# A change to a kernel

A Trainium2 kernel in raw Bass. Each change is traced through the code before it is run; then its result is given, and at the end why.

## The inputs

From the reference program:

~~~python
D_MODEL = 1024
BATCH = 1
SEQ = 256
DEPTH = 2
HEAD_DIM = 64
ROPE_THETA = 10000.0
NORM_EPS = 1e-6
NEG = -1e30
BRANCH_W = D_MODEL // 2
N_BRANCH = 4
NSA_HEADS = BRANCH_W // HEAD_DIM
NSA_KV = 2
NSA_R = NSA_HEADS // NSA_KV
CMP_LEN = 32
CMP_STRIDE = 16
CMP_HIDDEN = 256
SEL_LEN = 64
SEL_TOPK = 16
NSA_WINDOW = 512
SEL_Q_CHUNK = 32
FORCE_BONUS = 1e3
SWA_HEADS = BRANCH_W // HEAD_DIM
SWA_KV = 2
SWA_R = SWA_HEADS // SWA_KV
SWA_WINDOW = 128
Q_BLOCK = 128
CONV_CH = BRANCH_W
CONV_WIDTH = 31
POOL_CH = BRANCH_W
POOL_WINDOWS = (2, 4, 8, 16)
POOL_GROUPS = 4
POOL_GROUP_CH = POOL_CH // POOL_GROUPS
D_FF = ((8 * D_MODEL // 3) + 127) // 128 * 128
FFN_CONV_WIDTH = 3
IN_SIZES = (
    NSA_HEADS * HEAD_DIM,
    3 * 2 * NSA_KV * HEAD_DIM,
    3 * NSA_HEADS,
    SWA_HEADS * HEAD_DIM,
    2 * SWA_KV * HEAD_DIM,
    2 * CONV_CH,
    POOL_CH,
)
IN_COLS = sum(IN_SIZES)
DEPTH_2 = 1
CTX_LEN = 256
GRID_W = 64
SSD_HEADS = 16
SSD_HEAD_DIM = 64
SSD_GROUPS = 2
OFF_Z = 0
def setup_inputs(seed=0):
    out = dict(first_inputs(seed))
    for name, value in second_inputs(seed + 1).items():
        if name != "x":
            out[name + "_2"] = value
    return out
def setup_inputs(seed=0):
    import zlib
    import numpy as np
    out = dict(_drawn_inputs(seed))
    spreads = {}
    factors = {'swa_sinks': 4.641,
     'conv_b': 4.104,
     'conv_ln_b': 8.0,
     'ffn_conv_b': 4.75,
     'ctx_2': 8.0,
     'c_ctx_2': 7.734,
     'b_mod_2': 7.028,
     'conv_b_2': 8.0,
     'a_log_2': 3.998,
     'd_skip_2': 64.0,
     'ssd_norm_g_2': 28.351,
     'q_norm_g_2': 8.0,
     'k_norm_g_2': 8.0,
     'ln1_b_2': 2.768,
     'b_rg_2': 37.259,
     'b_re_2': 64.0,
     'ln2_b_2': 2.76}
    for name, (base, spread) in spreads.items():
        noise = np.random.default_rng([zlib.crc32(name.encode()), seed]).standard_normal(out[name].shape)
        drawn = base * np.exp(spread * noise) if base else spread * noise
        out[name] = jnp.asarray(drawn.astype(out[name].dtype))
    for name, factor in factors.items():
        out[name] = (out[name] * factor).astype(out[name].dtype)
    return out
~~~

## The kernel

This version passes the check below. Parts that the changes do not touch are left out, as marked.

~~~python
from contextlib import ExitStack
import numpy as np
import concourse.bass as bass
import concourse.mybir as mybir
F32 = mybir.dt.float32
F32R = mybir.dt.float32r
ALU = mybir.AluOpType
ACT = mybir.ActivationFunctionType
AX_X = mybir.AxisListType.X
P = 128
T = 256
TT = T // P
D = 1024
KD = D // P
# ... lines 15 to 18 left out
EPS = 1e-6
# ... lines 20 to 23 left out
TAPS = 31
# ... lines 25 to 84 left out
class Jobs:
    def __init__(self, psum, filled, drained, region=REGION, ring=4):
        self.psum, self.filled, self.drained, self.region, self.ring = psum, filled, drained, region, ring
        self.jobs, self.turn, self.sum, self.next = {}, {}, {}, 0
    def plan(self, name, region=None, drains=1):
        if region is None:
            region, self.next = f"a{self.next % self.ring}", self.next + 1
        before, turn = self.sum.get(region, 0), self.turn.get(region, 0)
        self.jobs[name] = (region, turn + 1, before, before + drains)
        self.turn[region], self.sum[region] = turn + 1, before + drains
    def out(self, name):
        at, width = self.region[self.jobs[name][0]]
        return self.psum[:, at:at + width]
    def claim(self, pe, name):
        region, _, before, _ = self.jobs[name]
# ... lines 100 to 103 left out
    def wait_filled(self, eng, name):
        region, turn, _, _ = self.jobs[name]
        eng.wait_ge(self.filled[region], turn)
    def drain(self, ins, name):
        ins.then_inc(self.drained[self.jobs[name][0]], 1)
    def wait_drained(self, eng, name):
        region, _, _, after = self.jobs[name]
        eng.wait_ge(self.drained[region], after)
class Signal:
    def __init__(self, sem):
        self.sem, self.n = sem, 0
    def up(self, ins):
        self.n += 1
        ins.then_inc(self.sem, 1)
    def here(self, eng, less=0):
        if self.n - less > 0:
            eng.wait_ge(self.sem, self.n - less)
# ... lines 121 to 136 left out
FIRST_C, FIRST_BA, FIRST_BG, FIRST_GATE, FIRST_UP, FIRST_WO, FIRST_FFN, FIRST_DOWN = 8, 10, 12, 14, 30, 38, 42, 64
# ... lines 138 to 140 left out
def plan_layer(jobs):
# ... lines 142 to 164 left out
    jobs.before_rounds = {r: jobs.sum.get(r, 0) for r in ("a2", "a3")}
# ... lines 166 to 174 left out
        if i == 0:
            jobs.plan("kc", "a0", drains=3)
    for i in range(2):
# ... lines 178 to 195 stand in the diff
    for c in range(2):
        for t in range(TT):
            jobs.plan(("wo", c, t), ("s0", "s1", "t", "u")[2 * t + c])
# ... lines 199 to 203 left out
    for i, r in zip(range(3, MOD_STEPS), ("s0", "s1", "t")):
        jobs.plan(("mod", i), r)
        jobs.plan(("modT", i), r)
# ... lines 207 to 213 stand in the diff
    drained = {r: sems(f"drained_{r}") for r in REGION}
    jobs = Jobs(psum, filled, drained)
    plan_layer(jobs)
# ... lines 217 to 224 left out
    conv_done = sems("conv_done")
    stat_ready = sems("stat_ready")
    lnstd_ready = sems("lnstd_ready")
# ... lines 228 to 230 left out
    cmp_p = sems("cmp_p")
# ... lines 232 to 237 left out
    ob_hi, ob_lo = sems("ob_hi"), sems("ob_lo")
# ... lines 239 to 263 left out
    ln_tm = pt_flat[:, 0:1024].rearrange("p (t c) -> p t c", t=2)
# ... lines 265 to 273 left out
    mixT, bglu, cpad, acc, tmp, mixS = (mem[k] for k in ("mixT", "bglu", "cpad", "acc", "tmp", "mixS"))
    brS = {n: mem["brS"][:, :, i, :, :] for i, n in enumerate((0, 2, 3))}
    brS[1] = mem["br1"]
    cols, rows, const = mem["cols"], mem["rows"], mem["const"]
    def K(name, a=0, b=None):
        at, width = CONST[name]
        return const[:, at + a:at + (width if b is None else b)]
# ... lines 281 to 294 left out
    stats, mv, lnstd = small[:, 104:116].rearrange("p (t s) -> p t s", t=2), small[:, 116:120].rearrange("p (t s) -> p t s", t=2), small[:, 120:122]
# ... lines 296 to 299 left out
    msq = small[:, 184:188]
    csc = mem["csc"]
# ... lines 302 to 315 left out
    def split_hi(act, n):
        before = user_before(n)
        if before is not None:
            c = SPLIT_CHUNKS[before[1]]
            act.wait_ge(used[c % SLOTS], before[0] * (N_LAYER_CHUNKS // SLOTS) + (c // SLOTS + 1))
        c = SPLIT_CHUNKS[n]
        act.wait_ge(landed[c % SLOTS], (l * (N_LAYER_CHUNKS // SLOTS) + (c // SLOTS + 1)) * 16)
        act.activation(hi_of(n), ring[:, c % SLOTS, :], ACT.Copy).then_inc(hi_ready, 1)
    def split_lo(eng, n):
        assert eng is nc.vector or n in POOL_LOWS
        half = slice(0, CH) if n not in POOL_LOWS else slice(CH // 2, CH) if eng is nc.vector else slice(0, CH // 2)
        eng.wait_ge(hi_ready, n + 1)
        eng.tensor_tensor(low_of(n)[:, half], ring[:, SPLIT_CHUNKS[n] % SLOTS, half], hi_of(n)[:, half].bitcast(F32), ALU.subtract)\
           .then_inc(lo_dve if eng is nc.vector else lo_pool, 1)
# ... lines 330 to 345 left out
    def tensor_program(pe):
# ... lines 347 to 352 left out
        def done_with(ins):
            ins.then_inc(used[(state["chunk"] - 1) % SLOTS], 1)
# ... lines 355 to 361 left out
        def transpose4(name, blocks):
            jobs.claim(pe, name)
            out = jobs.out(name)
            for i, b in enumerate(blocks):
                n = b.shape[1]
                mm = pe.transpose(out[0:n, i * P:(i + 1) * P], b, ident)
                if i == 0 and len(blocks) > 1:
                    carry(mm)
            jobs.fill(mm, name)
        def mod_half(i, half):
# ... lines 372 to 374 left out
            chunk = next_chunk().rearrange("p (k n) -> p k n", k=4)
# ... lines 376 to 435 left out
        for part in range(2):
# ... lines 437 to 465 left out
        def hid_half(kv, half):
            chunk = next_chunk().rearrange("p (l h) -> p l h", l=8)
# ... lines 468 to 487 left out
        for kv in range(2):
            for half in range(2):
                hid_half(kv, half)
                if (kv, half) == (1, 1):
# ... lines 492 to 494 left out
                    for t in range(TT):
                        mm = pe.matmul(jobs.out("gaT")[:, 24 * t:24 * t + 24], gaT[:, t * P:(t + 1) * P], K("sel", 0, 24), start=True, stop=True)
# ... lines 497 to 538 left out
        def gate_chunks(n):
            for _ in range(n):
                i = gate_at["n"]
                if i < 16:
                    if i == PAD_GATE:
                        next_chunk()
                        pe.sem_inc(used[(state["chunk"] - 1) % SLOTS], 1)
                    release(blocks_fm(("gate", i)))
                    gate_at["n"] += 1
                    if i in MOD_AFTER_GATE:
                        mod_half(*MOD_AFTER_GATE[i])
# ... lines 550 to 558 stand in the diff
            jobs.wait_drained(pe, ("rkT", t))
            jobs.wait_drained(pe, (("rqT", "rdT")[rq], t))
            for g in range(2):
                jobs.claim(pe, ("S", r, g))
# ... lines 563 to 581 left out
        def values(r):
            a, t = ROUNDS[r]
            v = ATT[a][3]
            name = ("O", max(a, 1), t)
            if a != 1:
# ... lines 587 to 593 stand in the diff
            for g in range(2):
                jobs.wait_drained(pe, ("PT", r, g))
            for kb in range(t + 1):
# ... lines 597 to 604 left out
        for r in range(len(ROUNDS) + 1):
# ... lines 606 to 615 left out
            gate_chunks(1)
            if r == 0:
                cmp_scores()
# ... lines 619 to 633 stand in the diff
                        pe.wait_ge(ob_lo, TT)
                    for name in {0: [("O", 1, 0), ("O", 1, 1)], 3: [("O", 2, 0), ("O", 2, 1)], 2: [("pool", 0), ("pool", 1)],
# ... lines 636 to 641 stand in the diff
                        out, fs = jobs.out(name)[:, b * T:(b + 1) * T], slice((2 * i + b) * P, (2 * i + b + 1) * P)
                        for k in range(4):
                            mm = pe.matmul(out, hi[:, k, fs], brS[n][:, 0, k, :], start=(k == 0), stop=False)
                            if k == 0:
                                carry(mm)
                            pe.matmul(out, hi[:, k, fs], brS[n][:, 1, k, :], start=False, stop=False)
                            mm = pe.matmul(out, lo[:, k, fs], brS[n][:, 0, k, :], start=False, stop=(k == 3))
                    jobs.fill(mm, name)
                release(name)
        for c in range(2):
            for half in range(2):
                hi, lo = (part.rearrange("p (k n) -> p k n", k=4) for part in next_split())
# ... lines 654 to 673 left out
        for j in range(FB):
            hi, lo = (part.rearrange("p (k m) -> p k m", k=KD) for part in next_split())
# ... lines 676 to 693 left out
        for i in range(FB // 2):
            hi, lo = (part.rearrange("p (q n) -> p q n", q=BLOCKS) for part in next_split())
# ... lines 696 to 718 left out
    def scalar_program(act, next_heads):
        order = Signal(a_order)
# ... lines 721 to 739 left out
        def copy_out(name, dst, src=None, scale=1.0, func=ACT.Copy):
            jobs.wait_filled(act, name)
            jobs.drain(act.activation(dst, jobs.out(name) if src is None else src, func, scale=scale), name)
# ... lines 743 to 766 left out
        for t in range(TT):
            copy_out(("qT", t), qTs[:, 0, :, t * P:(t + 1) * P], jobs.out(("qT", t)).rearrange("p (m t) -> p m t", m=4), 0.125)
        split_hi(act, FIRST_BA + 1)
        def ba_out(i):
            copy_out(("ba", i), bglu[:, 2 * i:2 * i + 2, TAPS - 1:TAPS - 1 + T], jobs.out(("ba", i)).rearrange("p (b t) -> p b t", b=2))
        ba_out(0)
        copy_out(("hid", 0), hsum[:, 0, :], jobs.out(("hid", 0))[:, 0:T])
# ... lines 774 to 776 left out
        copy_out(("bg", 0), sg[:, 0, :], func=ACT.Sigmoid)
        copy_out(("hid", 1), hsum[:, 1, :], jobs.out(("hid", 1))[:, 0:T])
        split_hi(act, FIRST_GATE)
        copy_out("gaT", small[:, 0:48], jobs.out("gaT")[:, 0:48], func=ACT.Sigmoid)
        copy_out(("bg", 1), sg[:, 1, :], func=ACT.Sigmoid)
        for t in range(TT):
            copy_out(("rqT", t), qTs[:, 1, :, t * P:(t + 1) * P], jobs.out(("rqT", t)).rearrange("p (m t) -> p m t", m=4), 0.125)
            copy_out(("rdT", t), qTs[:, 2, :, t * P:(t + 1) * P], jobs.out(("rdT", t)).rearrange("p (m t) -> p m t", m=4), 0.125)
        split_hi(act, FIRST_GATE + 1)
        for kv in range(2):
            for ht in range(2):
# ... lines 788 to 792 left out
                copy_out(("hidT", kv), dst, src, func=ACT.Gelu_apprx_tanh)
        gate_at = {"n": 0}
        def gate_out(n):
            for _ in range(n):
                i = gate_at["n"]
                if i < 16:
                    n = BRANCH_ORDER[i // 4]
                    copy_out(("gate", i), gate_of[n][:, i % 4 * 512:(i % 4 + 1) * 512], func=ACT.Sigmoid if n == BRANCH_ORDER[-1] and i > 13 else ACT.Copy)
# ... lines 801 to 812 left out
        def cmp_exps():
            for t in range(TT):
                act.wait_ge(cmp_s, t + 1)
                act.activation(csc[:, t, :], csc[:, t, :], ACT.Exp).then_inc(cmp_e, 1)
        def pool_out():
            for i in range(2):
                jobs.wait_filled(act, ("pool", i))
                for b in range(2):
                    n = 2 * i + b
                    jobs.drain(act.activation(brS[2][:, 0, n, :], jobs.out(("pool", i))[:, b * T:(b + 1) * T], ACT.Copy,
                                              scale=C("pool_s", n, n + 1)), ("pool", i))
        def out_copy(r):
            a, t = ROUNDS[r]
            if a > 0:
                copy_out(("O", a, t), brS[(0, 0, 3)[a]][:, 0, :, t * P:(t + 1) * P], jobs.out(("O", a, t)).rearrange("p (m t) -> p m t", m=4))
        def turned_out(r, g):
# ... lines 829 to 836 stand in the diff
                mod_out(MOD_AFTER_GATE[done][0])
# ... lines 838 to 856 stand in the diff
            g = gate_of[n][:, 0:blocks * 512]
            for i in range(blocks):
                jobs.wait_drained(act, ("gate", 4 * BRANCH_ORDER.index(n) + i))
# ... lines 860 to 862 left out
        gate_out(1)
        gate_hi()
        open_gates(BRANCH_ORDER[2])
# ... lines 866 to 875 stand in the diff
                                          scale=C("ln_g", b, b + 1), bias=C("ln_b", b, b + 1)), ("obT", t))
            jobs.wait_drained(act, ("obT", t))
# ... lines 878 to 884 stand in the diff
            act.activation(mixS[:, 0, 2 * i:2 * i + 2, :], mixT[:, 2 * i:2 * i + 2, :], ACT.Copy).then_inc(mix_hi, 1)
        mix_high(0)
        mix_high(1)
        split_hi(act, FIRST_WO + 1)
# ... lines 889 to 896 left out
        for c in range(2):
            for n in range(FIRST_WO + 2 + 2 * c, FIRST_WO + 4 + 2 * c):
# ... lines 899 to 937 left out
    def vector_program(dve, next_heads):
        order = Signal(v_order)
        conv = Signal(conv_done)
# ... lines 941 to 952 left out
        def low_parts(kind, turn, dst):
            for t in range(TT):
                for c in range(2):
                    dve.wait_ge(h_hi, 4 * turn + 2 * t + c + 1)
                    part = dst[:, :, 4 * c:4 * c + 4, t * P:(t + 1) * P]
                    jobs.drain(dve.tensor_tensor(part[:, 1, :, :], jobs.out((kind, t, c)).rearrange("p (m t) -> p m t", m=4),
                                                 part[:, 0, :, :].bitcast(F32), ALU.subtract), (kind, t, c))
        def mod_in(i):
# ... lines 961 to 963 left out
            jobs.drain(dve.tensor_tensor(mem["modT"][:, bass.ds(at, 4), :], jobs.out(name)[:, 0:8].rearrange("p (b v) -> p b v", v=2),
# ... lines 965 to 1014 left out
        for t in range(TT):
            jobs.wait_filled(dve, ("rkT", t))
            jobs.drain(dve.tensor_copy(rkT[:, :, t * P:(t + 1) * P], jobs.out(("rkT", t))[:, 0:384].rearrange("p (m t) -> p m t", m=3)), ("rkT", t))
        split_lo(dve, FIRST_BA + 1)
        jobs.wait_drained(dve, ("c", 1))
        for g in range(4):
# ... lines 1021 to 1037 left out
            dve.tensor_tensor(out[:, 0:16], out[:, 0:16], cpad[:, g, 16:32], ALU.subtract).then_inc(pooled, 1)
# ... lines 1039 to 1046 left out
        def conv_steps(n):
            for _ in range(n):
                i = conv_at["n"]
                if i >= 4 * TAPS:
                    return
                k, b = divmod(i, 4)
                w = C("conv_w", TAPS * b + k, TAPS * b + k + 1)
                if k == 0:
                    conv.up(dve.tensor_scalar(acc[:, b, :], bglu[:, b, 0:T], w, C("conv_b", b, b + 1), ALU.mult, ALU.add))
                else:
                    conv.here(dve, less=3)
                    conv.up(dve.scalar_tensor_tensor(out=acc[:, b, :], in0=bglu[:, b, k:k + T], scalar=w, in1=acc[:, b, :],
                                                     op0=ALU.mult, op1=ALU.add))
                conv_at["n"] += 1
        def cmp_blocks():
            jobs.wait_filled(dve, "kc")
            for g in range(2):
                jobs.drain(dve.tensor_copy(kblk[64 * g:64 * g + 64, 16 * g:16 * g + CMP_N], jobs.out("kc")[64 * g:64 * g + 64, 0:CMP_N]), "kc")
            jobs.drain(dve.tensor_tensor(vblk[:, :].rearrange("p (h d) -> p h d", h=8), bc(jobs.out("kc")[:, DH:2 * DH].unsqueeze(1), [P, 8, DH]),
                                         bc(K("blk8").unsqueeze(2), [P, 8, DH]), ALU.mult), "kc")
        def pool_low():
            for i in range(2):
                region, _, before, _ = jobs.jobs[("pool", i)]
                dve.wait_ge(drained[region], before + 2)
                for b in range(2):
                    n = 2 * i + b
                    jobs.drain(dve.scalar_tensor_tensor(out=brS[2][:, 1, n, :], in0=jobs.out(("pool", i))[:, b * T:(b + 1) * T],
                                                        scalar=C("pool_s", n, n + 1), in1=brS[2][:, 0, n, :].bitcast(F32),
                                                        op0=ALU.mult, op1=ALU.subtract), ("pool", i))
        def cmp_mask():
            for t in range(TT):
                jobs.wait_filled(dve, ("cs", t))
                s3 = csc[:, t, :].rearrange("p (h n) -> p h n", h=8)
                jobs.drain(dve.tensor_tensor(s3, jobs.out(("cs", t))[:, 0:P].rearrange("p (h n) -> p h n", h=8),
                                             bc(K("cmp_mask", 16 * t, 16 * t + 16).unsqueeze(1), [P, 8, 16]), ALU.add), ("cs", t))
                jobs.wait_drained(dve, ("cs", t))
                order.up(dve.tensor_reduce(cmax[:, t, :], s3, AX_X, ALU.max))
                order.here(dve)
                dve.tensor_tensor(s3, s3, bc(cmax[:, t, :].unsqueeze(2), [P, 8, 16]), ALU.subtract).then_inc(cmp_s, 1)
        def mask(r, g):
# ... lines 1087 to 1091 left out
            m = K("band" if a == 2 else "full_causal", 2 * P - nk, 2 * P)
            s3 = sc_of(r, g)[:, :, 0:nk]
            jobs.drain(dve.tensor_tensor(s3, jobs.out(name).rearrange("p (j k) -> p j k", j=4)[:, :, 0:nk],
# ... lines 1095 to 1103 left out
            order.here(dve)
            order.up(dve.tensor_tensor(nm, nm, sink, ALU.max))
            order.here(dve)
            order.up(dve.tensor_tensor(sinkv[:, g, :], sink, nm, ALU.subtract))
            order.here(dve)
            dve.tensor_scalar(nm, nm, -1.0, None, ALU.mult).then_inc(masked, 1)
        sinks_seen = Signal(tail_sent)
        def weigh(r, g):
# ... lines 1112 to 1114 left out
            if a == 2:
                sinks_seen.n += 1
                sinks_seen.here(dve)
                order.up(dve.tensor_tensor(d, d, sinkv[:, g, :], ALU.add))
                order.here(dve)
            order.up(dve.reciprocal(c, d))
            order.here(dve)
            if a < 2:
                order.up(dve.tensor_tensor(c, c, ga[:, t, 1 + a, :].rearrange("p (j g) -> p j g", g=2)[:, :, g], ALU.mult))
                order.here(dve)
# ... lines 1125 to 1127 left out
        def cmp_weigh():
            for t in range(TT):
                dve.wait_ge(cmp_e, t + 1)
                order.up(dve.tensor_reduce(cden[:, t, :], csc[:, t, :].rearrange("p (h n) -> p h n", h=8), AX_X, ALU.add))
                order.here(dve)
                order.up(dve.reciprocal(ccoef[:, t, :], cden[:, t, :]))
                order.here(dve)
                order.up(dve.scalar_tensor_tensor(out=ccoef[:, t, :], in0=ccoef[:, t, :], scalar=K("cmp_valid", t, t + 1),
                                                  in1=ga[:, t, 0, :], op0=ALU.mult, op1=ALU.mult))
                order.here(dve)
                s3 = csc[:, t, :].rearrange("p (h n) -> p h n", h=8)
                dve.tensor_tensor(s3, s3, bc(ccoef[:, t, :].unsqueeze(2), [P, 8, 16]), ALU.mult).then_inc(cmp_p, 1)
        def out_low(r):
            a, t = ROUNDS[r]
            if a > 0:
                region, _, before, _ = jobs.jobs[("O", a, t)]
                part = brS[(0, 0, 3)[a]][:, :, :, t * P:(t + 1) * P]
                dve.wait_ge(drained[region], before + 1)
                jobs.drain(dve.tensor_tensor(part[:, 1, :, :], jobs.out(("O", a, t)).rearrange("p (m t) -> p m t", m=4),
                                             part[:, 0, :, :].bitcast(F32), ALU.subtract), ("O", a, t))
        for r in range(len(ROUNDS) + 1):
            if r < len(ROUNDS):
                mask(r, 0)
# ... lines 1151 to 1158 stand in the diff
                cmp_blocks()
            if r == 1:
                cmp_weigh()
            if r >= 2:
                out_low(r - 2)
            if r < len(ROUNDS):
                weigh(r, 0)
                weigh(r, 1)
# ... lines 1167 to 1187 stand in the diff
                              ALU.subtract).then_inc(mix_lo, 1)
        k = 0
        for bi, n in enumerate(BRANCH_ORDER):
            dve.wait_ge(gates_ready, bi + 1)
            for i in range(4):
# ... lines 1193 to 1199 left out
                else:
                    if k >= 2:
                        dve.wait_ge(mixed, k - 1)
# ... lines 1203 to 1218 stand in the diff
        mix_low(2)
        mix_low(3)
        split_lo(dve, FIRST_WO + 1)
        def post_gain(kind, c, t):
# ... lines 1223 to 1225 left out
            jobs.drain(dve.tensor_tensor(tm[:, t, cs], jobs.out(name), R["post_mix" if kind == "wo" else "post_ffn"][:, cs], ALU.mult), name)
# ... lines 1227 to 1235 left out
        for c in range(2):
            for n in range(FIRST_WO + 2 + 2 * c, FIRST_WO + 4 + 2 * c):
# ... lines 1238 to 1246 left out
        for j in range(FB):
            u = hq[j % 2][:, (j // 2 % 2) * 512:(j // 2 % 2) * 512 + 512]
            out = jobs.out(("ffn", j))
            for step in (1, 2):
                for b in range(2):
# ... lines 1252 to 1255 left out
                    else:
                        order.here(dve, less=1)
                    ins = dve.scalar_tensor_tensor(out=u[:, b * T + step:(b + 1) * T], in0=out[:, b * T:(b + 1) * T - step], scalar=w,
                                                   in1=u[:, b * T + step:(b + 1) * T], op0=ALU.mult, op1=ALU.add)
                    if step == 2 and b == 1:
                        jobs.drain(ins, ("ffn", j))
# ... lines 1262 to 1275 left out
    def gpsimd_program(pool):
        order = Signal(g_order)
        def chain(ins):
            order.up(ins)
            order.here(pool)
        def pre_roots(turn):
            for t in range(TT):
                pool.wait_ge(squares, 2 * turn + t + 1)
                chain(pool.tensor_scalar(msq[:, t:t + 1], ss[:, t:t + 1], 1.0 / D, EPS, ALU.mult, ALU.add))
                pool.tensor_tensor(rstd[:, t:t + 1], msq[:, t:t + 1], K("mhalf", 0, 1), ALU.pow).then_inc(rstd_ready, 1)
                pool.wait_ge(rstd_ready, 4 * turn + t + 1)
        def post_roots(turn):
            for t in range(TT):
                pool.wait_ge(post_sq, 4 * turn + 3 + t)
                chain(pool.tensor_tensor(msq[:, t:t + 1], ss4[:, t, 0:1], ss4[:, t, 1:2], ALU.add))
                chain(pool.tensor_scalar(msq[:, t:t + 1], msq[:, t:t + 1], 1.0 / D, EPS, ALU.mult, ALU.add))
                pool.tensor_tensor(rstd[:, 2 + t:3 + t], msq[:, t:t + 1], K("mhalf", 0, 1), ALU.pow).then_inc(rstd_ready, 1)
# ... lines 1293 to 1300 left out
        for m in range(4):
            kv = m // 2
            for par in range(2):
                src = cdT[64 * par:64 * par + 64, m, :].rearrange("p (n r) -> p n r", r=16)
                for half in range(2):
                    s = src[:, half:half + CMP_N, :].rearrange("p n (l r) -> p l n r", r=2)[:, :, :, par]
                    ps = C("pos", 16 * kv + 8 * half, 16 * kv + 8 * half + 8)[64 * par:64 * par + 64, :]
                    ins = pool.tensor_tensor(flat[64 * par:64 * par + 64, kv, 8 * half:8 * half + 8, m % 2, :], s,
# ... lines 1309 to 1311 left out
                    else:
                        order.up(ins)
            order.here(pool)
        for n in POOL_LOWS:
            split_lo(pool, n)
            pool.wait_ge(lo_pool, n - POOL_LOWS[0] + 1)
        for t in range(TT):
            pool.wait_ge(stat_ready, t + 1)
            chain(pool.tensor_scalar(msq[:, 2:3], mv[:, t, 1:2], 1.0, EPS, ALU.mult, ALU.add))
            pool.tensor_tensor(lnstd[:, t:t + 1], msq[:, 2:3], K("mhalf", 0, 1), ALU.pow).then_inc(lnstd_ready, 1)
            pool.wait_ge(lnstd_ready, t + 1)
        k = 0
        for n in BRANCH_ORDER[1:]:
            for i in range(4):
                jobs.wait_drained(pool, ("up", n, i))
                if k >= 4:
                    pool.wait_ge(mixed, k - 3)
                dst = mixT[:, 2 * i:2 * i + 2, :].rearrange("p b t -> p (b t)")
                pool.tensor_tensor(dst, dst, tmp[:, k % 2, :], ALU.add).then_inc(mixed, 1)
                k += 1
        post_roots(0)
        pre_roots(1)
        for j in range(FB):
            u = hq[j % 2][:, (j // 2 % 2) * 512:(j // 2 % 2) * 512 + 512]
            pool.wait_ge(gelued, j + 1)
            if j:
# ... lines 1338 to 1342 left out
            pool.tensor_tensor(fT[:, 1, j, :], f32, fT[:, 0, j, :].bitcast(F32), ALU.subtract).then_inc(f_ready, 1)
# ... lines 1344 to 1387 left out
        for half in range(2):
# ... lines 1389 to 1435 left out
        for part, r in zip("GU", expert_regions(e)):
# ... lines 1437 to 1439 left out
MOE_ORDER = [("G", 0), ("U", 0), ("G", 1), ("U", 1), ("D", 0), ("G", 2), ("U", 2), ("D", 1), ("G", 3), ("U", 3), ("D", 2), ("D", 3)]
def block2(nc, mem, ring, landed, used, wts, psum, sems, cols_dram, rows_dram, ctx_dram, out_dram):
# ... lines 1442 to 1444 left out
    jobs = Jobs(psum, filled, drained, region, ring=3)
# ... lines 1446 to 1521 left out
    stats, mv, lstd, lms = small2(24).rearrange("p (t c s) -> p t c s", t=2, c=2), small2(4).rearrange("p (t s) -> p t s", t=2), small2(2), small2(2)
# ... lines 1523 to 1531 left out
    def K(name, a=0, b=None):
        o, width = CONST[name]
        return const[:, o + a:o + (width if b is None else b)]
# ... lines 1535 to 1544 left out
    def wait_expert(eng, step, part, e, what):
# ... lines 1546 to 1554 left out
    def split_hi(act, step, n):
        c = first_moe + n
        act.wait_ge(used[(c - SPLITS) % SLOTS], step * turns + ((c - SPLITS) // SLOTS + 1))
        act.wait_ge(landed[c % SLOTS], step * (turns * 16) + (c // SLOTS + 1) * 16)
        act.activation(split[:, n % SPLITS, 0, :], ring[:, c % SLOTS, :], ACT.Copy).then_inc(hi_ready, 1)
    def split_lo(dve, step, n):
        dve.wait_ge(hi_ready, step * len(MOE_ORDER) + (n + 1))
        dve.tensor_tensor(split[:, n % SPLITS, 1, :], ring[:, (first_moe + n) % SLOTS, :], split[:, n % SPLITS, 0, :].bitcast(F32),
                          ALU.subtract).then_inc(lo_ready, 1)
    with nc.Block() as block:
# ... lines 1565 to 1577 left out
        def _(pe):
# ... lines 1579 to 1588 left out
            def done_with(ins):
                ins.then_inc(used[(state["chunk"] - 1) % SLOTS], 1)
# ... lines 1591 to 1593 left out
            def transpose4(name, blocks, step=P):
                jobs.claim(pe, name)
                out = jobs.out(name)
                for i, b in enumerate(blocks):
                    mm = pe.transpose(out[0:b.shape[1], i * step:i * step + P], b, ident)
                    if i == 0 and len(blocks) > 1:
                        carry(mm)
                jobs.fill(mm, name)
# ... lines 1602 to 1618 left out
            def tokens(kind, tiles, names, halves=(0, 1)):
                for half in halves:
                    chunk = next_chunk().rearrange("p (k n) -> p k n", k=4)
# ... lines 1622 to 1655 left out
            for b in range(DX):
                if b % 2 == 0:
                    chunk = next_chunk().rearrange("p (k m) -> p k m", k=KD)
# ... lines 1659 to 1787 left out
            for i in range(8):
                chunk = next_chunk().rearrange("p (k n) -> p k n", k=2)
# ... lines 1790 to 1811 left out
            pe.sem_inc(used[(state["chunk"] - 1) % SLOTS], 1)
# ... lines 1813 to 1821 left out
            def expert_in(step, n):
                part, e = MOE_ORDER[n]
                hi, lo = (w.rearrange("p (k m) -> p k m", k=KD) for w in parts(step, n))
                wait_expert(pe, step, part, e, "claim")
# ... lines 1826 to 1833 left out
                mm.then_inc(filled[expert_regions(e)["GU".index(part)]], 1)
# ... lines 1835 to 1885 left out
        def _(act):
            order = Signal(a_order)
            def copy_out(name, dst, src=None, scale=1.0, func=ACT.Copy):
                jobs.wait_filled(act, name)
                jobs.drain(act.activation(dst, jobs.out(name) if src is None else src, func, scale=scale), name)
# ... lines 1891 to 1893 left out
            def scale_act(name, dst, block, shift, v):
                jobs.wait_filled(act, name)
                for b in range(4):
# ... lines 1897 to 1900 left out
                    else:
                        jobs.drain(ins, name)
# ... lines 1903 to 1952 left out
            def exps(n):
                for g in range(2):
# ... lines 1955 to 1958 left out
                    jobs.drain(act.activation(p[:, n % 2, g, :], jobs.out(("S", n, g)), ACT.Exp, bias=nm[:, k:k + 1], accum_out=dn[:, k:k + 1]),
# ... lines 1960 to 2050 left out
        def _(dve):
            order = Signal(v_order)
            def chain(ins):
                order.up(ins)
                order.here(dve)
# ... lines 2056 to 2060 left out
            def scale_in(name, dst, block, shift, v):
                jobs.wait_filled(dve, name)
                for b in range(4):
# ... lines 2064 to 2067 left out
                    else:
                        jobs.drain(ins, name)
# ... lines 2070 to 2074 left out
            jobs.drain(dve.tensor_tensor(dtr[:, :, :], jobs.out("dt")[:, 0:128].rearrange("p (i h) -> p i h", i=4),
# ... lines 2076 to 2131 left out
            def taps(b):
# ... lines 2133 to 2135 left out
                for n, k in enumerate((0, 1, 3, 4)):
                    sh = k - 2
                    lo, hi = max(0, -sh), T - max(0, sh)
                    ins = dve.scalar_tensor_tensor(out=dst[:, :, lo:hi], in0=src[:, :, lo + sh:hi + sh], scalar=C("conv_w", 5 * b + k, 5 * b + k + 1),
# ... lines 2140 to 2142 left out
                    else:
                        jobs.drain(ins, ("xbc", b))
# ... lines 2145 to 2151 left out
            jobs.drain(dve.tensor_copy(acs[:, :, :], jobs.out("cum")[:, 0:256].rearrange("p (i h) -> p i h", i=4)), "cum")
            jobs.wait_drained(dve, "cum")
            dve.tensor_tensor(dw[:, :, :], acs[:, :, 32:64], acs[:, :, 0:32], ALU.subtract).then_inc(diff_ready, 1)
            dve.wait_ge(decays, 3)
            dve.tensor_tensor(dw[:, :, :], dw[:, :, :], dt[:, :, :], ALU.mult).then_inc(dw_ready, 1)
            for t in range(TT):
# ... lines 2158 to 2160 left out
                jobs.drain(dve.tensor_tensor(cb[:, t, 1, :, :], src, bc(K("tri_l").unsqueeze(1), [P, 2, P]), ALU.mult), ("cb", t))
            slot = {0: 0, 1: 0, 2: 1, 3: 3, 4: 3, 5: 2}
            prev = {1: 0, 2: 0, 4: 3, 5: 3}
            for n, (i, d) in enumerate(STATES):
                for g in range(2):
# ... lines 2166 to 2168 left out
                    if n in prev:
# ... lines 2170 to 2172 left out
                        jobs.drain(dve.tensor_tensor(dst, dst, jobs.out(name), ALU.add), name)
                    else:
                        jobs.drain(dve.tensor_copy(dst, jobs.out(name)), name)
                    jobs.wait_drained(dve, name)
                    dve.sem_inc(h_ready, 1)
            def decay_diffs(n):
                t, g, quad = UNITS[n]
                for d in range(2):
# ... lines 2181 to 2187 left out
                    for h in range(4):
# ... lines 2189 to 2193 left out
                        else:
                            jobs.drain(ins, name)
                    jobs.wait_drained(dve, name)
                    dve.sem_inc(aq_diff, 1)
            def gather_y(t, g):
# ... lines 2199 to 2203 left out
                jobs.drain(dve.tensor_tensor(yy, jobs.out(name), yy, ALU.add), name)
                jobs.wait_drained(dve, name)
                for d in range(2):
# ... lines 2207 to 2209 left out
                    jobs.drain(dve.tensor_tensor(tb.rearrange("p (h c) -> p h c", c=DH), jobs.out(name).rearrange("p (h c) -> p h c", c=DH),
# ... lines 2211 to 2230 left out
            for n in range(len(PAIRS)):
                if n % 2 == 1:
                    jobs.wait_filled(dve, ("PT", n - 1, 1))
                    jobs.drain(dve.tensor_copy(pt[:, (n - 1) % 2, 1, :], jobs.out(("PT", n - 1, 1))), ("PT", n - 1, 1))
# ... lines 2235 to 2242 left out
            for t in range(TT):
                for h in range(2):
                    name = ("mixT", h, t)
                    jobs.wait_filled(dve, name)
                    jobs.drain(dve.tensor_tensor(mixT[:, 4 * h:4 * h + 4, t * P:(t + 1) * P], jobs.out(name).rearrange("p (b t) -> p b t", b=4),
# ... lines 2248 to 2256 left out
            def residual(v, which, sources):
                for t in range(TT):
# ... lines 2259 to 2265 left out
                    dve.bn_aggr(mv[:, t, :], stats[:, t, :, :].rearrange("p c s -> p (c s)")).then_inc(ln_stat, 1)
# ... lines 2267 to 2272 left out
            def out_source(t, c):
# ... lines 2274 to 2276 left out
                def done(ins):
                    jobs.drain(ins, name)
# ... lines 2279 to 2287 left out
            for t in range(TT):
                for c in range(2):
                    dve.wait_ge(h_hi, 2 * t + c + 1)
                    part = hfS[:, :, 4 * c:4 * c + 4, t * P:(t + 1) * P]
                    dve.tensor_tensor(part[:, 1, :, :], hf[:, 4 * c:4 * c + 4, t * P:(t + 1) * P], part[:, 0, :, :].bitcast(F32),
                                      ALU.subtract).then_inc(h_lo, 1)
# ... lines 2294 to 2299 left out
            jobs.drain(dve.tensor_tensor(lg[:, :, :], jobs.out("route")[:, 0:40].rearrange("p (t n) -> p t n", t=2),
# ... lines 2301 to 2317 left out
            dve.tensor_tensor(es[:, :, :], es[:, :, :], bc(r2b.unsqueeze(2), [P, 2, 4]), ALU.subtract).then_inc(r_logits, 1)
# ... lines 2319 to 2333 left out
            for t in range(TT):
                ins = dve.tensor_tensor(comb[:, t, :].rearrange("p (g e) -> p g e", g=4), bc(goh[:, t, :].unsqueeze(2), [P, 4, 4]),
# ... lines 2336 to 2350 left out
            def hidden_lo(step, e):
                dve.wait_ge(hid_hi, step * EXPERT_STEP + (e + 3))
                dve.tensor_tensor(hidS[:, e % 2, 1, :], hid[:, e % 2, :], hidS[:, e % 2, 0, :].bitcast(F32), ALU.subtract).then_inc(hid_ready, 1)
# ... lines 2354 to 2400 left out
        def _(pool):
            order = Signal(g_order)
            def chain(ins):
                order.up(ins)
                order.here(pool)
            def inv_roots(turn, dst, total, n, sig, eps=EPS, scratch=None):
                w = dst.shape[1]
                chain(pool.tensor_scalar(scratch[:, 0:w], total, 1.0 / n, eps, ALU.mult, ALU.add))
                pool.tensor_tensor(dst, scratch[:, 0:w], K("mhalf", 0, w), ALU.pow).then_inc(sig, 1)
# ... lines 2410 to 2447 left out
            def ln_roots(v):
                for t in range(TT):
                    pool.wait_ge(ln_stat, v * TT + t + 1)
                    chain(pool.tensor_scalar(lms[:, 0:1], mv[:, t, 1:2], 1.0, LN_EPS, ALU.mult, ALU.add))
                    pool.tensor_tensor(lstd[:, t:t + 1], lms[:, 0:1], K("mhalf", 0, 1), ALU.pow).then_inc(ln_std, 1)
# ... lines 2453 to 2469 left out
def build_program(nc, x_in, ctx_in, cond, weights, cols, rows, cols2, rows2, const, out):
    with ExitStack() as ctx:
        keep = dict(x=(TT, D), const=(N_CONST,), cond=(16 + MODS,), cvec=(KD, 32), modT=(MODS, 2))
        mem = {k: ctx.enter_context(nc.sbuf_tensor(f"sb_{k}", [P, *s], F32)) for k, s in keep.items()}
# ... lines 2474 to 2485 left out
        with ExitStack() as first:
# ... lines 2487 to 2520 left out
            with nc.Block() as block:
# ... lines 2522 to 2535 left out
                def _(pool):
# ... lines 2537 to 2539 left out
                    pool.memset(mem1["bglu"][:, :, 0:TAPS - 1], 0.0).then_inc(zeroed, 1)
# ... lines 2541 to 2603 left out
    up, gates, ffn = n_split(gate_val), [], []
# ... lines 2605 to 2679 left out
~~~

## The check

Each version is built for the chip and then run in the instruction-level simulator with its race detector on. The run must end, and the outputs must be finite and agree with the reference within bounds. A version can fail by a data race, a semaphore race, a deadlock, NaN or inf, wrong values, a read of memory that it has not written, or a refusal by the build. The simulator fills memory that was never written with NaN and refuses most reads of bytes that still belong to an earlier tile.

## Change 1, to the kernel above

~~~diff
--- before.py
+++ after.py
@@ -178,18 +178,18 @@
         jobs.plan(("pool", i), ("t", "u")[i], drains=4)
     for t in range(TT):
         jobs.plan(("cs", t), ("u", "t")[t])
-    for t in range(TT):
-        jobs.plan(("cpT", t), "u")
+    jobs.plan("cpT", "u")
     for a, t in ROUNDS:
         if a >= 1:
             jobs.plan(("O", a, t), "u", drains=2)
     for i in range(MOD_STEPS // 2):
         jobs.plan(("mod", i), "t")
         jobs.plan(("modT", i), "t")
-    for t in range(TT):
-        jobs.plan(("convT", t))
     for n in BRANCH_ORDER:
         for i in range(4):
+            if (n, i) == CONV_BEFORE:
+                for t in range(TT):
+                    jobs.plan(("convT", t))
             if (n, i) in OB_BEFORE:
                 jobs.plan(("obT", OB_BEFORE[(n, i)]), drains=4)
             jobs.plan(("up", n, i))
@@ -207,7 +207,8 @@
     for c in range(2):
         for t in range(TT):
             jobs.plan(("down", c, t), ("s0", "s1", "t", "u")[2 * t + c])
-OB_BEFORE = {(0, 2): 0, (3, 0): 1}
+CONV_BEFORE = (0, 3)
+OB_BEFORE = {(3, 1): 0, (3, 2): 1}
 BRANCH_ORDER = (2, 0, 3, 1)
 def layer_block(nc, l, mem, ring, ring_low, landed, used, wts, psum, sems, cols_dram, rows_dram, turner_in, placed, wait_x, wait_scratch):
     filled = {r: sems(f"filled_{r}") for r in REGION}
@@ -550,9 +551,8 @@
                     if i in TURN_AFTER_GATE:
                         mod_turn(TURN_AFTER_GATE[i])
         def cmp_out():
-            for t in range(TT):
-                pe.wait_ge(cmp_p, t + 1)
-                transpose4(("cpT", t), [csc[:, t, :]])
+            pe.wait_ge(cmp_p, TT)
+            transpose4("cpT", [csc[:, t, :] for t in range(TT)])
         def scores(r):
             a, t = ROUNDS[r]
             _, rq, rk, _ = ATT[a]
@@ -587,7 +587,7 @@
                 jobs.claim(pe, name)
             if a == 0:
                 jobs.wait_drained(pe, "kc")
-                jobs.wait_drained(pe, ("cpT", t))
+                jobs.wait_drained(pe, "cpT")
                 for j in range(4):
                     pe.matmul(jobs.out(name)[:, j * P:(j + 1) * P], vblk[:, j * P:(j + 1) * P], mem["cpT"][:, t, :], start=(j == 0), stop=False,
                               skip_group_check=True)
@@ -619,15 +619,17 @@
             if r >= 1:
                 values(r - 1)
         gate_chunks(16)
-        for t in range(TT):
-            pe.wait_ge(conv_done, 4 * TAPS)
-            transpose4(("convT", t), [acc[:, b, t * P:(t + 1) * P] for b in range(4)])
+        def conv_turns(n, i):
+            if (n, i) == CONV_BEFORE:
+                for t in range(TT):
+                    pe.wait_ge(conv_done, 4 * TAPS)
+                    transpose4(("convT", t), [acc[:, b, t * P:(t + 1) * P] for b in range(4)])
+            if (n, i) in OB_BEFORE:
+                t = OB_BEFORE[(n, i)]
+                jobs.wait_drained(pe, ("convT", t))
+                transpose4(("obT", t), [ln_tm[:, t, b * P:(b + 1) * P] for b in range(4)])
         for bi, n in enumerate(BRANCH_ORDER):
             for half in range(2):
-                if (n, 2 * half) in OB_BEFORE:
-                    t = OB_BEFORE[(n, 2 * half)]
-                    jobs.wait_drained(pe, ("convT", t))
-                    transpose4(("obT", t), [ln_tm[:, t, b * P:(b + 1) * P] for b in range(4)])
                 hi, lo = (part.rearrange("p (k n) -> p k n", k=4) for part in next_split())
                 if half == 0:
                     if n == 1:
@@ -636,6 +638,7 @@
                                  1: []}[n]:
                         jobs.wait_drained(pe, name)
                 for i in range(2):
+                    conv_turns(n, 2 * half + i)
                     name = ("up", n, 2 * half + i)
                     jobs.claim(pe, name)
                     for b in range(2):
@@ -829,8 +832,12 @@
             a, t = ROUNDS[r]
             n = (t + 1) * 512
             copy_out(("PT", r, g), pt[:, g, 0:t + 1, :, :].rearrange("p k j q -> p (k j q)"), jobs.out(("PT", r, g))[:, 0:n])
-        def gate_step():
+        def cmp_copy():
+            copy_out("cpT", mem["cpT"][:, :, :].rearrange("p t q -> p (t q)"), jobs.out("cpT")[:, 0:TT * P])
+        def gate_step(between=None):
             gate_out(1)
+            if between is not None:
+                between()
             gate_hi()
             done = gate_at["n"] - 1
             if MOD_AFTER_GATE.get(done, (0, 0))[1] == 1:
@@ -838,19 +845,16 @@
         for r in range(len(ROUNDS) + 1):
             if r < len(ROUNDS):
                 exps(r, 0)
-                if r == 1:
-                    cmp_exps()
                 exps(r, 1)
-            gate_step()
+            gate_step(cmp_copy if r == 1 else None)
             if r == 0:
                 pool_out()
-            if r == 1:
-                for t in range(TT):
-                    copy_out(("cpT", t), mem["cpT"][:, t, :], jobs.out(("cpT", t))[:, 0:P])
             if r >= 1:
                 for g in range(2):
                     turned_out(r - 1, g)
             gate_step()
+            if r == 0:
+                cmp_exps()
             if r >= 1:
                 out_copy(r - 1)
         def open_gates(n, blocks=4):
@@ -866,10 +870,11 @@
         gate_out(1)
         gate_hi()
         open_gates(BRANCH_ORDER[3], 2)
-        split_hi(act, FIRST_UP + 2)
-        split_hi(act, FIRST_UP + 3)
+        for n in range(FIRST_UP + 2, FIRST_UP + 6):
+            split_hi(act, n)
         for t in range(TT):
-            split_hi(act, FIRST_UP + 4 + t)
+            if t == 1:
+                split_hi(act, FIRST_UP + 6)
             jobs.wait_filled(act, ("obT", t))
             for b in range(4):
                 jobs.drain(act.activation(acc[:, b, t * P:(t + 1) * P], jobs.out(("obT", t))[:, b * P:(b + 1) * P], ACT.Silu,
@@ -878,7 +883,7 @@
             jobs.wait_drained(act, ("up", BRANCH_ORDER[0], 3))
             act.activation(brS[1][:, 0, :, t * P:(t + 1) * P], acc[:, :, t * P:(t + 1) * P], ACT.Copy).then_inc(ob_hi, 1)
         load_rows(act, "post_mix", 2 * D, mem["rows_mix"][:, :, :].rearrange("p i c -> p (i c)"), mix_rows_in)
-        for n in range(FIRST_UP + 6, FIRST_WO + 1):
+        for n in range(FIRST_UP + 7, FIRST_WO + 1):
             split_hi(act, n)
         def mix_high(i):
             act.wait_ge(mixed, 9 + i)
@@ -1151,8 +1156,6 @@
                 mask(r, 1)
             if 2 * r - 1 in TURN_AFTER_GATE:
                 mod_in(TURN_AFTER_GATE[2 * r - 1])
-            if r == 1:
-                cmp_mask()
             split_lo(dve, FIRST_GATE + 2 * r + 1)
             if r == 0:
                 pool_low()
@@ -1167,21 +1170,25 @@
             split_lo(dve, FIRST_GATE + 2 * r + 2)
             if 2 * r in TURN_AFTER_GATE:
                 mod_in(TURN_AFTER_GATE[2 * r])
+            if r == 0:
+                cmp_mask()
             conv_steps(12)
         split_lo(dve, FIRST_GATE + 15)
         out_low(len(ROUNDS) - 1)
-        conv_steps(4 * TAPS)
+        conv_steps(8)
         split_lo(dve, FIRST_UP)
-        for t in range(TT):
-            jobs.wait_filled(dve, ("convT", t))
-            order.up(dve.bn_stats(stats[:, t, :], jobs.out(("convT", t))))
-            order.here(dve)
-            dve.bn_aggr(mv[:, t, :], stats[:, t, :]).then_inc(stat_ready, 1)
-        for t in range(TT):
-            dve.wait_ge(lnstd_ready, t + 1)
-            jobs.drain(dve.tensor_scalar(ln_tm[:, t, :], jobs.out(("convT", t)), mv[:, t, 0:1], lnstd[:, t:t + 1],
-                                         ALU.subtract, ALU.mult), ("convT", t))
+        conv_steps(6)
         split_lo(dve, FIRST_UP + 1)
+        def conv_norm():
+            for t in range(TT):
+                jobs.wait_filled(dve, ("convT", t))
+                order.up(dve.bn_stats(stats[:, t, :], jobs.out(("convT", t))))
+                order.here(dve)
+                dve.bn_aggr(mv[:, t, :], stats[:, t, :]).then_inc(stat_ready, 1)
+            for t in range(TT):
+                dve.wait_ge(lnstd_ready, t + 1)
+                jobs.drain(dve.tensor_scalar(ln_tm[:, t, :], jobs.out(("convT", t)), mv[:, t, 0:1], lnstd[:, t:t + 1],
+                                             ALU.subtract, ALU.mult), ("convT", t))
         def mix_low(i):
             dve.wait_ge(mix_hi, i + 1)
             dve.tensor_tensor(mixS[:, 1, 2 * i:2 * i + 2, :], mixT[:, 2 * i:2 * i + 2, :], mixS[:, 0, 2 * i:2 * i + 2, :].bitcast(F32),
@@ -1203,16 +1210,21 @@
                     dst = tmp[:, k % 2, :]
                     k += 1
                 jobs.drain(dve.tensor_tensor(dst, jobs.out(name), g2, ALU.mult), name)
-                if i % 2 == 1:
+                if (n, i + 1) == CONV_BEFORE:
+                    conv_norm()
+                if (n, i + 1) == (3, 3):
+                    for t in range(TT):
+                        dve.wait_ge(ob_hi, t + 1)
+                        part = brS[1][:, :, :, t * P:(t + 1) * P]
+                        dve.tensor_tensor(part[:, 1, :, :], acc[:, :, t * P:(t + 1) * P], part[:, 0, :, :].bitcast(F32),
+                                          ALU.subtract).then_inc(ob_lo, 1)
+                if i % 2 == 0:
+                    conv_steps(3)
+                else:
                     chunk = 2 * bi + i // 2
-                    if chunk == 4:
-                        for t in range(TT):
-                            dve.wait_ge(ob_hi, t + 1)
-                            part = brS[1][:, :, :, t * P:(t + 1) * P]
-                            dve.tensor_tensor(part[:, 1, :, :], acc[:, :, t * P:(t + 1) * P], part[:, 0, :, :].bitcast(F32),
-                                              ALU.subtract).then_inc(ob_lo, 1)
                     if chunk < 7:
                         split_lo(dve, FIRST_UP + chunk + 2)
+                    conv_steps(5 if chunk < 2 else 4 * TAPS)
                     if chunk == 6:
                         mix_low(0)
                         mix_low(1)
~~~

### Trace

1. Hunks in order.
 - Plan: `("cpT", 0)` and `("cpT", 1)` become one job `"cpT"` on region u. The two `convT` jobs move from before all `up` jobs to just before `("up", 0, 3)`.
 - Constants: `CONV_BEFORE = (0, 3)`, and `OB_BEFORE` becomes `{(3, 1): 0, (3, 2): 1}`.
 - PE `cmp_out`: one `cmp_p` wait of 2, and two transposes into u. `values` waits for `"cpT"`.
 - PE tail: `conv_turns` before each `up` claim issues `convT` and `obT`.
 - ACT rounds: `cmp_copy` sits inside `gate_step`, and `cmp_exps` moves from r=1 to the end of r=0.
 - ACT tail: `split_hi` of FIRST_UP+4 and +5 comes before the `obT` loop, +6 inside it, +7 onward after it.
 - DVE rounds: `cmp_mask` moves from r=1 to the end of r=0.
 - DVE tail: the conv steps are spread out, `conv_norm` runs inside the branch loop, and the `ob_lo` block moves.
 - The GpSimd program is not in the diff.

2. Does merged `cpT` fit and count correctly? Two 128-column fp32 blocks are 1024 bytes of a region that already takes four 128-column blocks for `O`. `jobs.plan("cpT", "u")` has drains=1, and `copy_out("cpT", ...)` drains once. The copy writes both `t` halves of `mem["cpT"]` before `jobs.wait_drained(pe, "cpT")` passes. `pe.wait_ge(cmp_p, TT)` needs 2, and `cmp_weigh` gives one per t. Closed.

3. Does the early `cmp_mask` lock up round 0? DVE reaches it after `pool_low`, `cmp_blocks`, `weigh(0, *)` and `split_lo(FIRST_GATE + 2)`. PE's `cmp_scores` at r=0 needs pool drained (ACT `pool_out`, DVE `pool_low`) and kc drained (DVE `cmp_blocks`), all earlier. ACT's `cmp_exps` follows both gate steps, and then waits for `cmp_s` 1 and 2, which `cmp_mask` gives. In r=1 `cmp_weigh` waits for `cmp_e` 1 and 2, already issued. The exact place of `cmp_out` in round 1 is in left-out lines; in the printed ones nothing cyclic appears. `cmp_copy` delays the following `gate_hi`, which makes FIRST_GATE+4, while DVE needs only up to +3 before `cmp_weigh`. Closed as far as printed.

4. Does PE claim order equal plan order? With b the ring index of `("up", 2, 0)`: up(2,0..3) = b..b+3, up(0,0..2) = b+4..b+6, convT0 = b+7, convT1 = b+8, up(0,3) = b+9, up(3,0) = b+10, obT0 = b+11, up(3,1) = b+12, obT1 = b+13, up(3,2) = b+14, up(3,3) = b+15. `conv_turns(n, 2 * half + i)` precedes each claim, so PE issues in that order. With a ring of 4, convT0 needs up(2,3) drained, convT1 needs up(0,0), up(0,3) needs up(0,1), and obT0 needs convT0. All are earlier on PE. Closed.

5. Are all 124 conv steps issued before `conv_norm`? `4 * TAPS` = 124. If the loop has 7 trips (ROUNDS itself is left out), rounds give 84, and +8 +6 = 98. Branch 2: +3, +5, +3, +5 = 114. Branch 0: i=0 gives 117; i=1 has chunk 2, so `conv_steps(4 * TAPS)` finishes at 124 whatever the earlier count. `conv_norm` comes at `(n, i + 1) == CONV_BEFORE`, that is n=0, i=2. PE's `pe.wait_ge(conv_done, 4 * TAPS)` can therefore be met if DVE gets through i=1. Closed for this count.

6. What does DVE wait for between i=1 and `conv_norm`? In branch 0, the first non-initial branch, the destination is `tmp`:
 `if k >= 2: dve.wait_ge(mixed, k - 1)`, then `dst = tmp[:, k % 2, :]`, `k += 1`.
 Trips: (0,0) has k=0, no wait. (0,1) has k=1, no wait. (0,2) has k=2, so DVE waits for `mixed >= 1`. This wait precedes the multiply into `tmp` for (0,2), and `conv_norm` comes after that multiply.
 Do lines 1193 to 1199, left out, change k? The GpSimd loop reads `tmp[:, k % 2, :]` with its own k starting at 0 on `BRANCH_ORDER[1:]`, whose first entry is n=0. For the slots and the `mixed` counts to match, the DVE k at (0,0) must be 0 as well, so the trips above stand.

7. Who raises `mixed`? `pool.tensor_tensor(dst, dst, tmp[:, k % 2, :], ALU.add).then_inc(mixed, 1)` in GpSimd's branch loop. Its count is 3 branches × 4 = 12. `mix_high(i)` waits for `9 + i`; for i=0 that is the count after the ninth add, up(1,0), and i=3 gives 12. The count has room for no further increments by a first-branch write, so the first value of 1 comes from GpSimd's trip k=0.

8. Can GpSimd reach its trip k=0? Just before that loop, in the unchanged program, stands
 `for t in range(TT): pool.wait_ge(stat_ready, t + 1) ... pool.wait_ge(lnstd_ready, t + 1)`.
 `stat_ready` is raised by `dve.bn_aggr(mv[:, t, :], stats[:, t, :]).then_inc(stat_ready, 1)`, which now lives only in `conv_norm`. Before the change these statistics ran ahead of the DVE branch loop, so GpSimd was past them. Now GpSimd sits at `stat_ready >= 1` with `mixed` at 0.
 The Trainium skill's GPSIMD Engine Reference describes one Pool NX sequencer that broadcasts each instruction to the cores. A wait in that stream keeps the later add from being issued, so the add cannot overtake the wait.

9. Does another route break the cycle? DVE at (0,2) waits for `mixed >= 1`; GpSimd must pass `stat_ready >= 2` first; `stat_ready` needs DVE to go past (0,2). The cycle has two members and no dependence on timing. PE can issue convT0 and convT1 (conv_done 124 reached at i=1, up(2,3) and up(0,0) drained), but nothing reads them. PE then fills up(0,3) and stops further on, since obT0 needs convT0 drained. ACT stops at `jobs.wait_filled(act, ("obT", 0))` at the latest. Neither of these raises `mixed` or `stat_ready`.

10. Remaining places. ACT's early `split_hi` of FIRST_UP+4 and +5 waits on earlier splits being used: `user_before` is left out, so the exact slot cannot be formed. The moved `ob_lo` block waits for `ob_hi` after up(3,2) is multiplied; PE issues obT1 before up(3,2), so that order would be consistent. In `conv_norm`, the second loop waits for `lnstd_ready`, which GpSimd would give if it were not followed by the cycle; it is not the obstacle, since GpSimd is already parked at `stat_ready`. Whether buffers such as `mixT` share bytes with `bglu` is in left-out allocation lines and does not affect step 9.

11. Weighing. No data race or value fault shows ahead of the stop. The merged `cpT` and early compression steps close on printed waits. The cycle between `dve.wait_ge(mixed, 1)` at up(0,2) and `pool.wait_ge(stat_ready, 1)` is met on every schedule in the first layer, before any output is stored. The forecast is that the run never ends: a deadlock.

Verdict before the run: it deadlocks (chance of passing: 3 in 100).

### Result

The version deadlocked.

~~~text
DeadlockException: Deadlock detected!
simulate(): machine quiescent with 49 timeline(s) still parked — deadlock:
  core 0 I-11248: parked on SemWait { wait: SyncWait { sync_type: semaphore, id: 145, ant_name: Some("stat_ready_0"), wait_mode: sem_ge_imm, wait_value: Some(1), wait_reg: None }, receive_overhead_ns: 35 }
  core 0 I-15905: parked on SemWait { wait: SyncWait { sync_type: semaphore, id: 104, ant_name: Some("used_0"), wait_mode: sem_ge_reg, wait_value: None, wait_reg: Some("SP_tmp_99") }, receive_overhead_ns: 0 }
  core 0 I-2178: parked on SemWait { wait: SyncWait { sync_type: semaphore, id: 127, ant_name: Some("drained_a2_0"), wait_mode: sem_ge_imm, wait_value: Some(10), wait_reg: None }, receive_overhead_ns: 29 }
[cut]
~~~

## Trying a fix

Steps 6 to 9 found this fault: `stat_ready_0` with wait value 1 is GpSimd's wait ahead of its branch loop. The repair waits for the statistics at `CONV_BEFORE` inside that loop, matching `conv_norm`. The `used_0` and `drained_a2_0` waits (10) are likely consequences; the rest is cut.

~~~diff
--- before.py
+++ after.py
@@ -1328,12 +1328,13 @@
             split_lo(pool, n)
             pool.wait_ge(lo_pool, n - POOL_LOWS[0] + 1)
-        for t in range(TT):
-            pool.wait_ge(stat_ready, t + 1)
-            chain(pool.tensor_scalar(msq[:, 2:3], mv[:, t, 1:2], 1.0, EPS, ALU.mult, ALU.add))
-            pool.tensor_tensor(lnstd[:, t:t + 1], msq[:, 2:3], K("mhalf", 0, 1), ALU.pow).then_inc(lnstd_ready, 1)
-            pool.wait_ge(lnstd_ready, t + 1)
         k = 0
         for n in BRANCH_ORDER[1:]:
             for i in range(4):
+                if (n, i) == CONV_BEFORE:
+                    for t in range(TT):
+                        pool.wait_ge(stat_ready, t + 1)
+                        chain(pool.tensor_scalar(msq[:, 2:3], mv[:, t, 1:2], 1.0, EPS, ALU.mult, ALU.add))
+                        pool.tensor_tensor(lnstd[:, t:t + 1], msq[:, 2:3], K("mhalf", 0, 1), ALU.pow).then_inc(lnstd_ready, 1)
+                        pool.wait_ge(lnstd_ready, t + 1)
                 jobs.wait_drained(pool, ("up", n, i))
                 if k >= 4:
~~~

GpSimd can add up(0,0), up(0,1) and up(0,2) before it waits for `stat_ready`. DVE has multiplied all three before `conv_norm`, so both sides meet there, and `lnstd_ready` lets DVE go on to up(0,3). Semaphore totals stay the same. The remaining risk is a second fault in the later obT, split or allocation lines, some of them left out; the printed waits close in order, so passing is likely. Chance of passing: 85 in 100.

The patched version passed the check.

The pass confirms that moving GpSimd's wait to the (0, 3) trip removes the cycle, and that no second fault stops the check; it was not run on a chip. The patch cures the fault and keeps the whole change. The add of up(0,2) comes before the roots, and DVE drains up(0,3) only after `conv_norm`, so no overlap asked for is given up and no order beyond the need is added. The fault shows at no other printed place.

## Why change 1 failed

The rule comes from the code: each engine meets its waits in program order, so two engines whose next waits each need a signal that stands behind the other's wait never go on. Before the change, the statistics ran ahead of DVE's branch loop, which protected the same GpSimd lines. The Trainium skill's hang guide lists unsatisfiable semaphore waits as a cause of hangs, so a chip would hang too (not run).

The trace in hindsight. The forecast of a deadlock was right. Steps 6 to 8 decided it, and they hold.

Step 9 is false in "stops further on, since obT0 needs convT0 drained". By step 4's own positions, up(3,0) = b+10 reuses the region of up(0,2) = b+6. DVE is parked before draining up(0,2), so PE stops at the claim of up(3,0), before obT0.

Step 6 rested on left-out lines for k, backed by GpSimd's matching `tmp` slots. Steps 3 and 10 left the place of `cmp_out` and the value of `user_before` open; step 5 assumed seven trips. The patched version passed with the DVE, PE and ACT parts unchanged, so in the simulator those places cause no failure.

To carry over. When a producer's signal is moved later into a loop that also waits on another engine, check where that engine waits for the signal: it must not do so ahead of a signal of its own that the producer needs first. Here any place for the wait after GpSimd's first add meets DVE's wait for `mixed >= 1`; the patch takes the trip that matches `conv_norm`. Raising the moved signal before the producer's first such wait would also break the cycle.
